# A change to a kernel

A Trainium2 kernel in Tile. Each change is traced through the code before it is run; then its result is given, and at the end why.

## The inputs

From the reference program:

~~~python
D_MODEL = 1024
BATCH = 1
SEQ = 512
DEPTH = 2
GDN_HEADS = 4
GDN_HEAD_DIM = 128
CONV_WIDTH = 4
GDN_CHUNK = 64
DIFF_HEADS = 4
DIFF_QK_DIM = 64
DIFF_V_DIM = 2 * DIFF_QK_DIM
FOX_HEADS = 8
FOX_HEAD_DIM = D_MODEL // FOX_HEADS
D_FF = 4 * D_MODEL
PLE_DIM = 256
ROPE_THETA = 10000.0
Q_BLOCK = 128
EPS = 1e-6
NEG_INF = -1e30
N_EVEN = (DEPTH + 1) // 2
N_ODD = DEPTH // 2
GDN_QK = GDN_HEADS * GDN_HEAD_DIM
GDN_V = GDN_HEADS * GDN_HEAD_DIM
DIFF_Q = DIFF_HEADS * 2 * DIFF_QK_DIM
DIFF_V = DIFF_HEADS * DIFF_V_DIM
EVEN_SPLITS = [3 * GDN_QK, GDN_V, GDN_HEADS, GDN_HEADS, DIFF_Q, DIFF_Q, DIFF_V]
EVEN_IN = sum(EVEN_SPLITS)
EVEN_MIX = GDN_V + DIFF_V
ODD_MIX = FOX_HEADS * FOX_HEAD_DIM
ODD_SPLITS = [ODD_MIX, ODD_MIX, ODD_MIX, ODD_MIX, FOX_HEADS]
ODD_IN = sum(ODD_SPLITS)
kernel_name = 'hybrid_gdn_diffattn_fox_trunk'
_first_inputs = setup_inputs
~~~

The reference program's inputs, by name, type and shape:

~~~text
x: float32 [1, 512, 1024]
p: float32 [2, 1, 512, 256]
positions: int32 [1, 512]
norm_mix: float32 [2, 1024]
norm_mlp: float32 [2, 1024]
norm_final: float32 [1024]
w_in_even: float32 [1, 1024, 3592]
conv_w: float32 [1, 4, 1536]
a_log: float32 [1, 4]
dt_bias: float32 [1, 4]
gdn_norm: float32 [1, 128]
lam_q1: float32 [1, 64]
lam_k1: float32 [1, 64]
lam_q2: float32 [1, 64]
lam_k2: float32 [1, 64]
diff_norm: float32 [1, 128]
w_out_even: float32 [1, 1024, 1024]
w_in_odd: float32 [1, 1024, 4104]
b_forget: float32 [1, 8]
w_out_odd: float32 [1, 1024, 1024]
w_mlp_up: float32 [2, 1024, 4096]
w_mlp_down: float32 [2, 4096, 1024]
w_ple_proj: float32 [2, 256, 1024]
w_ple_gate: float32 [2, 1024, 1024]
~~~

## The kernel

This version passes the check below. Parts that the changes do not touch are left out, as marked.

~~~python
import math
from contextlib import ExitStack
import numpy as np
import concourse.bass as bass
import concourse.tile as tile
from concourse import mybir
from concourse._compat import with_exitstack
F32 = mybir.dt.float32
F32R = mybir.dt.float32r
I32 = mybir.dt.int32
AF = mybir.ActivationFunctionType
ALU = mybir.AluOpType
AX = mybir.AxisListType
PSUM = bass.MemoryType.PSUM
P = 128
T = 512
NT = T // P
D = 1024
KT = D // P
FF = 4096
HA = 4
HB = 4
HC = 8
EPS = 1e-6
BIG = 3.0e38
FMAX = float(np.finfo(np.float32).max)
ROOT_MAX = 1.8446742e19
NEG = -1e30
LAMBDA_INIT = 0.8 - 0.6 * math.exp(-0.3 * 0)
C_Q, C_K, C_V, C_Z, C_BA, C_QB, C_KB, C_VB = 0, 512, 1024, 1536, 2048, 2056, 2568, 3080
R_MIX, R_MLP, R_CONV, R_GDN, R_DIFF, R_ALL = 0, 16, 32, 80, 81, 82
BASE = 16
LEVELS = [16, 32, 64]
C_SEL, C_EYE, C_INV, N_COL = 0, HC, HC + BASE, HC + BASE + 32
TWO_PI = 2.0 * math.pi
def constants():
    r = np.arange(P)
    row, col = r[:, None], r[None, :]
    f = np.float32
    blocks = {"ident": row == col, "le": row <= col, "gt": row > col}
    blocks["minus_base"] = row // BASE == col // BASE
    for b in LEVELS[:-1]:
        blocks[f"mu{b}"] = (row // b % 2 == 0) & (col // b == row // b + 1)
    parts = [np.where(v, f(-1 if k == "minus_base" else 1), f(0)) for k, v in blocks.items()]
    parts.append(np.where(col <= row, f(0), f(NEG)))
    names = list(blocks) + ["cmask"]
# ... lines 47 to 54 left out
CONST_NAMES, CONST = constants()
N_MASK = len(CONST_NAMES)
N_GEN = 3
MM = 3
LAT = 1.4
ABREAST = 2
N_SP = 10
N_ST = 5
N_WARM = 15
class Tensor:
    def __init__(self, tc):
        self.tc, self.time = tc, 0.0
    def matmul(self, out, lhsT, rhs, start, stop):
        self.time += math.prod(rhs.shape[1:]) * (1 if rhs.dtype == F32R else 4) / 2400
        return self.tc.nc.tensor.matmul(out, lhsT=lhsT, rhs=rhs, start=start, stop=stop)
    def transpose(self, out, in_, ident):
        self.time += math.prod(out.shape[1:]) * 2 / 2400
        return self.tc.nc.tensor.transpose(out, in_, ident)
@with_exitstack
def trunk(ctx: ExitStack, tc: tile.TileContext, I, cst, out):
    nc = tc.nc
    V, S, G, PE = nc.vector, nc.scalar, nc.gpsimd, Tensor(tc)
    cp = ctx.enter_context(tc.tile_pool(name="cp", bufs=1))
    smp = ctx.enter_context(tc.tile_pool(name="smp", bufs=10))
    rawp = ctx.enter_context(tc.tile_pool(name="rawp", bufs=3))
    whp = ctx.enter_context(tc.tile_pool(name="whp", bufs=3))
    hlp = ctx.enter_context(tc.tile_pool(name="hlp", bufs=16))
    pmm = ctx.enter_context(tc.tile_pool(name="pmm", bufs=MM, space=PSUM))
    pax = ctx.enter_context(tc.tile_pool(name="pax", bufs=1, space=PSUM))
    def acc():
        return pmm.tile([P, T], F32, tag="mm", name="mm")
    def aux():
        return pax.tile([P, T], F32, tag="ax", name="ax", bufs=2)
    def aux2():
        return pax.tile([P, T], F32, tag="ax2", name="ax2", bufs=6 - MM)
    def hl():
        t = hlp.tile([P, 2, T], F32R, tag="hl", name="hl")
        return t[:, 0, :], t[:, 1, :]
    def small(w, name):
        return smp.tile([P, w], F32, tag=f"sm{w}", name=name)
    def v3(ap):
        return ap.rearrange("p (i c) -> p i c", c=P)
    def mid(ap):
        return ap.unsqueeze(1).broadcast_to([P, NT, P])
    def copy_hi(hi, src):
        S.activation(out=hi, in_=src, func=AF.Copy)
    def sub_lo(lo, src, hi, E=None):
        return (E or V).tensor_tensor(out=lo, in0=src, in1=hi.bitcast(F32), op=ALU.subtract)
    def split(hi, lo, src, E=None):
        copy_hi(hi, src)
        return sub_lo(lo, src, hi, E)
    ones = cp.tile([P, P], F32, name="ones")
    V.memset(ones, 1.0)
    nhalf = cp.tile([P, 16], F32, name="nhalf")
    V.memset(nhalf, -0.5)
    S.activation(out=small(1, "warm"), in_=nhalf[:, 0:1], func=AF.Square)
    gen = cp.tile([P, N_GEN * P], F32, name="gen")
    nc.scalar.dma_start(gen[:, 0:P], cst[:, 0:P])
    ident, m_le, m_gt = (gen[:, j * P:(j + 1) * P] for j in range(3))
    cmask = cp.tile([P, P], F32, name="cmask")
    ccol = cp.tile([P, N_COL], F32, name="ccol")
    xT, shared = [], {}
    cols = cp.tile([P, R_ALL], F32, name="cols")
    rstd_c = cp.tile([P, NT], F32, name="rstd_c")
    def wraw(src, spans, r0):
        raw = rawp.tile([P, 4, 256], F32, tag="raw", name="raw")
        at = 0
        for c0, n in spans:
            nc.sync.dma_start(
                raw[:, :, at:at + n], src[r0:r0 + 4 * P, c0:c0 + n].rearrange("(k p) c -> p k c", p=P))
            at += n
        return raw
    def wsplit(raw, E=None):
        w = whp.tile([P, 2, 4, 256], F32R, tag="whl", name="whl")
        split(w[:, 0], w[:, 1], raw, E)
        return w
    def wload(src, spans, r0=0):
        return [wsplit(wraw(src, spans, r0 + half * 4 * P)) for half in range(2)]
    def gemm_steps(ps, wh, m, act, korder=range(KT)):
        korder = list(korder)
        for j, kt in enumerate(korder):
            w = wh[kt // 4]
            h = w[:, 0, kt % 4, m * P:(m + 1) * P]
            l = w[:, 1, kt % 4, m * P:(m + 1) * P]
            ah, al = act[kt]
            first, last = j == 0, j == len(korder) - 1
            PE.matmul(ps, lhsT=h, rhs=ah, start=first, stop=False)
            PE.matmul(ps, lhsT=l, rhs=ah, start=False, stop=False)
            PE.matmul(ps, lhsT=h, rhs=al, start=False, stop=last)
            yield
    def gemm(*args):
        for _ in gemm_steps(*args):
            pass
    def gemm_tok_steps(ps, wh, act, i):
        for kt in range(KT):
            w = wh[kt // 4]
            ah, al = (a[:, i * P:(i + 1) * P] for a in act[kt])
            PE.matmul(ps, lhsT=ah, rhs=w[:, 0, kt % 4, :], start=kt == 0, stop=False)
            PE.matmul(ps, lhsT=ah, rhs=w[:, 1, kt % 4, :], start=False, stop=False)
            PE.matmul(ps, lhsT=al, rhs=w[:, 0, kt % 4, :], start=False, stop=kt == KT - 1)
            if kt % 2:
                yield
    def gemm_tok(*args):
        for _ in gemm_tok_steps(*args):
            pass
    def narrow_steps(ws, act, pool, tag, bufs):
# ... lines 161 to 165 left out
        yt = pool.tile([P, T], F32, tag=tag, name="narrow_t", bufs=bufs)[0:16]
        S.activation(out=yt, in_=ps[0:16], func=AF.Copy)
# ... lines 168 to 172 left out
        y = pool.tile([P, NT, 8], F32, name="narrow")
        V.tensor_copy(out=y, in_=pv[:, :, 8:16])
        V.tensor_tensor(out=y, in0=pv[:, :, 0:8], in1=y, op=ALU.add)
        return y
    def rsqrt(dst, ss, w, scale, eps=EPS, big=None, V=V):
        t = small(w, "rs_t")
        V.tensor_scalar(out=t, in0=ss, scalar1=scale, scalar2=eps, op0=ALU.mult, op1=ALU.add)
        if big is None:
            G.tensor_tensor(out=dst, in0=t, in1=nhalf[:, 0:w], op=ALU.pow)
            return
        ok = small(w, "rs_ok")
        V.tensor_scalar(out=ok, in0=t, scalar1=big, scalar2=None, op0=ALU.is_lt)
        V.tensor_scalar(out=t, in0=t, scalar1=big, scalar2=None, op0=ALU.min)
        G.tensor_tensor(out=t, in0=t, in1=nhalf[:, 0:w], op=ALU.pow)
        V.tensor_tensor(out=dst, in0=t, in1=ok, op=ALU.mult)
    def norm_tile(k, nrm, wcol):
        hi, lo = hl()
        w = cols[:, wcol + k:wcol + k + 1]
        S.activation(out=hi, in_=xT[k], func=AF.Copy, scale=w)
        V.scalar_tensor_tensor(out=lo, in0=xT[k], scalar=w, in1=hi.bitcast(F32), op0=ALU.mult, op1=ALU.subtract)
        nrm["act"].append((hi, lo))
        if k == 0:
            S.activation(out=nrm["s"], in_=xT[k], func=AF.Square)
        else:
            q = nrm["pool"].tile([P, T], F32, tag="sq", name="sq", bufs=2)
            S.activation(out=q, in_=xT[k], func=AF.Square)
            G.tensor_tensor(out=nrm["s"], in0=nrm["s"], in1=q, op=ALU.add)
    def norm_begin(pool):
        s = pool.tile([P, T], F32, tag="nrm_s", name="nrm_s", bufs=1)
        return {"s": s, "act": [], "pool": pool}
    def norm_sum(nrm):
        ps = aux()
        for i in range(NT):
            PE.matmul(ps[:, i:i + 1], lhsT=nrm["s"][:, i * P:(i + 1) * P], rhs=ones[:, 0:1], start=True, stop=True)
        rsqrt(rstd_c, ps[:, 0:NT], NT, 1.0 / D, big=BIG)
        nrm["diag"] = nrm["pool"].tile([P, T], F32, tag="sq", name="diag", bufs=2)
        V.tensor_tensor(out=v3(nrm["diag"]), in0=mid(ident), in1=rstd_c.broadcast_to([P, NT, P]), op=ALU.mult)
    def norm_spread(nrm):
        pb = aux()
        PE.matmul(pb, lhsT=ones, rhs=nrm["diag"], start=True, stop=True)
        S.activation(out=shared["rstd_b"], in_=pb, func=AF.Copy)
        return nrm["act"]
    def add_x(m, ps):
        V.tensor_tensor(out=xT[m], in0=ps, in1=xT[m], op=ALU.add)
    def even_mixer(act, first, wba):
        w_in = I["w_in_even"][0]
        with ExitStack() as es:
            gp = es.enter_context(tc.tile_pool(name="gp", bufs=1))
            def sp(name):
                return gp.tile([P, T], F32, tag="sp", name=name, bufs=N_SP)
            def st_(name):
                return gp.tile([P, T], F32, tag="st", name=name, bufs=N_ST)
            def dtmp(name):
                return gp.tile([P, T], F32, tag="d", name=name, bufs=3)
            dp = es.enter_context(tc.tile_pool(name="dp", bufs=1, space=bass.MemoryType.DRAM))
            gmask = gp.tile([P, (N_MASK - 4) * P], F32, name="gmask")
            nc.scalar.dma_start(gmask, cst[:, 3 * P:(N_MASK - 1) * P])
            gm = {n: gmask[:, j * P:(j + 1) * P] for j, n in enumerate(CONST_NAMES[3:-1])}
            wbs = gp.tile([P, KT, 16], F32R, name="wbs")
            split(wbs[:, :, 0:8], wbs[:, :, 8:16], wba)
            par = gp.tile([P, 2, HA], F32, name="par")
# ... lines 234 to 236 left out
            def gates():
                ba = yield from narrow_steps(wbs, act, gp, "st", N_ST)
                beta = gp.tile([P, NT, HA], F32, name="beta")
                S.activation(out=beta, in_=ba[:, :, 0:HA], func=AF.Sigmoid)
                y = gp.tile([P, NT, HA], F32, name="y")
                V.tensor_tensor(out=y, in0=ba[:, :, HA:], in1=par[:, 1, :].unsqueeze(1).broadcast_to([P, NT, HA]),
                                op=ALU.add)
                g = gp.tile([P, NT, HA], F32, name="g")
                log1pexp(g, y, [P, NT, HA], gp)
                V.scalar_tensor_tensor(out=g, in0=y, scalar=0.0, in1=g, op0=ALU.max, op1=ALU.add)
                ea = gp.tile([P, HA], F32, name="ea")
# ... lines 248 to 250 left out
                gr = gp.tile([P, 2, NT, HA], F32R, name="gr")
                split(gr[:, 0], gr[:, 1], g)
                m_gtr = gp.tile([P, P], F32R, name="m_gtr")
# ... lines 254 to 260 left out
                cum = gp.tile([P, 2, NT, HA], F32, name="cum")
                V.tensor_copy(out=cum.rearrange("p a i h -> p (a i h)"), in_=pc[:, 0:32])
                eg = gp.tile([P, 3, NT, HA], F32, name="eg")
# ... lines 264 to 270 left out
                ec = gp.tile([P, NT * HA, BASE], F32, name="ec")
# ... lines 272 to 275 left out
                PE.matmul(pe[:, 0:NT * HA * BASE], lhsT=gm["minus_base"], rhs=ecf, start=True, stop=True)
                pe = pe[:, 0:NT * HA * BASE].rearrange("p (n c) -> p n c", c=BASE)
                V.tensor_tensor(out=ec, in0=own, in1=pe, op=ALU.subtract)
                V.tensor_scalar(out=ec, in0=ec, scalar1=0.0, scalar2=None, op0=ALU.min)
                S.activation(out=ec, in_=ec, func=AF.Exp)
                st["ec"] = ec.rearrange("p (i h) c -> p i h c", h=HA)
            def conv_tile(ps, j, name):
                y = gp.tile([P, T], F32, tag="qkv", name=name, bufs=12)
                w = [cols[:, R_CONV + 12 * a + j:R_CONV + 12 * a + j + 1] for a in range(4)]
                S.activation(out=y, in_=ps, func=AF.Copy, scale=w[3])
                for a in (2, 1, 0):
                    d = 3 - a
                    V.scalar_tensor_tensor(out=y[:, d:], in0=ps[:, :T - d], scalar=w[a], in1=y[:, d:],
                                           op0=ALU.mult, op1=ALU.add)
                return y
            def silu(*tiles):
                for y in tiles:
                    S.activation(out=y, in_=y, func=AF.Silu)
            def hcol(name, h):
                return st[name][:, :, h]
            def bc(ap):
                return ap.broadcast_to([P, NT, P])
            def decays(h):
                parts = []
                for a in range(2):
                    b = st_("b").bitcast(F32R)
                    G.tensor_tensor(out=v3(b), in0=mid(m_le), in1=bc(st["gr"][:, a, :, h]), op=ALU.mult)
                    parts.append(b)
                yield 2.0
                et = sp("et")
                pdt = aux()
                for a, b in enumerate(parts):
                    PE.matmul(pdt, lhsT=st["m_gtr"], rhs=b, start=a == 0, stop=a == 1)
                S.activation(out=et, in_=pdt, func=AF.Exp)
                G.tensor_tensor(out=v3(et), in0=v3(et), in1=mid(m_le), op=ALU.mult)
                decay[h] = et
            def small_inverses(pair):
                lc, n = small_l[pair], 2 * NT
                lsc = dp.tile([P // BASE, BASE * n * BASE], F32, tag="lsc", name="lsc", bufs=1)
                nc.scalar.dma_start(lsc.rearrange("b (r n) -> b r n", r=BASE), lc.rearrange("p h i c -> p (h i c)"))
                lb = gp.tile([P, BASE, n, BASE], F32, tag="lb", name="lb", bufs=1)
# ... lines 317 to 319 left out
                yield 10.0
                xc = small_w[pair].rearrange("p h i c -> p (h i) c")
                tmp = gp.tile([P, n, BASE], F32, tag="xt", name="xt", bufs=1)
                for c in range(BASE - 1, 0, -1):
# ... lines 324 to 326 left out
                yield 10.0
                solved.append(pair)
            def gdn_head(h, qT, kT):
                while len(done) < h + 1 - ABREAST or h >= ABREAST and h not in vts:
                    yield 2.0
                if h >= ABREAST:
                    yield from decays(h)
                blk = [slice(i * P, (i + 1) * P) for i in range(NT)]
                pair, sub = h // 2, h % 2
                pg = aux()
                for i in range(NT):
                    PE.matmul(pg[:, blk[i]], lhsT=kT[:, blk[i]], rhs=kT[:, blk[i]], start=True, stop=True)
                pk = aux()
                for i in range(NT):
                    PE.transpose(pk[:, blk[i]], kT[:, blk[i]], ident)
                sq, kk = st_("sqk"), gp.tile([P, 2, NT], F32, tag="kk", name="kk", bufs=ABREAST)
                for i in range(NT):
                    S.activation(out=sq[:, blk[i]], in_=pk[:, blk[i]], func=AF.Square, accum_out=kk[:, 0, i:i + 1])
                kd = sp("kd")
                S.activation(out=kd, in_=pk, func=AF.Copy)
                dg = st_("dg")
                V.tensor_tensor(out=v3(dg), in0=v3(pg), in1=mid(gm["minus_base"]), op=ALU.mult)
                second = pair in small_l
                if not second:
                    small_l[pair] = gp.tile([P, 2, NT, BASE], F32, tag="lc", name="lc", bufs=1)
                    small_w[pair] = gp.tile([P, 2, NT, BASE], F32, tag="xc", name="xc", bufs=2)
                ag, xs = small_l[pair][:, sub], small_w[pair][:, sub]
                V.tensor_reduce(out=ag, in_=dg.rearrange("p (i b c) -> p i c b", i=NT, c=BASE), axis=AX.X, op=ALU.add)
                while h not in decay or "ec" not in st:
                    yield 1.0
                et = decay[h]
                u = sp("u")
                V.tensor_tensor(out=u, in0=pg, in1=et, op=ALU.mult)
                V.tensor_tensor(out=ag, in0=ag, in1=st["ec"][:, :, h, :], op=ALU.mult)
                yield 1.0
# ... lines 362 to 364 left out
                V.reciprocal(out=s, in_=n2)
                V.tensor_tensor(out=s, in0=s, in1=hcol("beta", h), op=ALU.mult)
                V.tensor_tensor(out=xs, in0=eye.unsqueeze(1).broadcast_to([P, NT, BASE]),
                                in1=s.broadcast_to([P, NT, BASE]), op=ALU.mult)
# ... lines 369 to 380 left out
                for i in range(NT):
                    PE.matmul(pq[:, blk[i]], lhsT=kT[:, blk[i]], rhs=qT[:, blk[i]], start=True, stop=True)
                V.tensor_tensor(out=et, in0=pq, in1=et, op=ALU.mult)
                G.tensor_tensor(out=v3(kd), in0=v3(kd), in1=bc(hcol("ekd", h)), op=ALU.mult)
                pq = aux()
                for i in range(NT):
                    PE.transpose(pq[:, blk[i]], qT[:, blk[i]], ident)
                sq, eq = st_("sqq"), kk[:, 1]
                for i in range(NT):
                    S.activation(out=sq[:, blk[i]], in_=pq[:, blk[i]], func=AF.Square, accum_out=eq[:, i:i + 1])
                V.tensor_scalar(out=eq, in0=eq, scalar1=EPS, scalar2=EPS * P, op0=ALU.add, op1=ALU.mult)
                yield 2.0
                while h not in vts or PE.time < vts[h][1]:
                    yield 1.0
                vT = vts[h][0]
                pv = aux()
                for i in range(NT):
                    PE.transpose(pv[:, blk[i]], vT[:, blk[i]], ident)
                vb = vT
                V.tensor_tensor(out=v3(vb), in0=v3(pv), in1=bc(n2), op=ALU.mult)
                yield 2.0
                while pair not in solved:
                    yield 1.0
                x, xc = sp("x"), small_w[pair][:, sub]
                for i in range(NT):
                    G.tensor_tensor(out=x[:, blk[i]].rearrange("p (b c) -> p b c", c=BASE),
                                    in0=xc[:, i, :].unsqueeze(1).broadcast_to([P, P // BASE, BASE]),
                                    in1=gm["minus_base"].rearrange("p (b c) -> p b c", c=BASE), op=ALU.mult)
                yield 2.0
                z = sp("z")
                pz = aux()
                for i in range(NT):
                    PE.transpose(pz[:, blk[i]], x[:, blk[i]], ident)
                S.activation(out=z, in_=pz, func=AF.Copy)
                def half(t, lv, odd):
                    return t.rearrange("p (n two l) -> p n two l", two=2, l=lv)[:, :, odd, :]
                for lv in LEVELS:
                    y, full = st_("yy"), lv == P // 2
                    if not full:
                        ub = st_("ub")
                        G.tensor_tensor(out=v3(ub), in0=v3(u), in1=mid(gm[f"mu{lv}"]), op=ALU.mult)
                        V.memset(half(y, lv, 1), 0.0)
                        ya, rows = half(y, lv, 0), slice(0, P)
                    else:
                        ub, ya, rows = u[0:lv], y[lv:, 0:T // 2], slice(lv, P)
                    py = aux()
                    for i in range(NT):
                        PE.matmul(py[:, i * 64:i * 64 + 64], lhsT=ub[:, blk[i]],
                                  rhs=half(x[0:lv if full else P, blk[i]], lv, 0), start=True, stop=True)
                    S.activation(out=ya, in_=py[rows, 0:T // 2] if full else
                                 py[:, 0:T // 2].rearrange("p (n l) -> p n l", l=lv), func=AF.Copy)
                    yield 1.1
                    pt = aux()
                    for i in range(NT):
                        yb = y[lv:, i * 64:i * 64 + 64] if full else y[:, blk[i]]
                        PE.matmul(pt[0:lv if full else P, i * 64:i * 64 + 64], lhsT=yb, rhs=half(z[rows, blk[i]], lv, 1),
                                  start=True, stop=True)
                    zo = half(z[0:lv if full else P], lv, 1)
                    V.tensor_tensor(out=zo, in0=zo, in1=pt[0:lv if full else P, 0:T // 2].rearrange(
                        "p (n l) -> p n l", l=lv), op=ALU.subtract)
                    yield 1.2
                    if not full:
                        px = aux()
                        for i in range(NT):
                            PE.transpose(px[:, blk[i]], z[:, blk[i]], ident)
                        S.activation(out=half(x, lv, 0), in_=half(px, lv, 0), func=AF.Copy)
                        yield 1.1
                o = u
                state = None
                yield 1.2
                for n in range(NT):
                    vn = gp.tile([P, P], F32, tag="vn", name="vn", bufs=2 * ABREAST)
                    if n:
                        pr = aux()
                        PE.matmul(pr[:, 0:P], lhsT=kT[:, blk[n]], rhs=state, start=True, stop=True)
                        rest = gp.tile([P, P], F32, tag="vn", name="rest", bufs=2 * ABREAST)
                        V.scalar_tensor_tensor(out=rest, in0=pr[:, 0:P], scalar=st["egc"][:, n, h:h + 1],
                                               in1=vb[:, blk[n]], op0=ALU.mult, op1=ALU.subtract)
                        yield 0.8
                    else:
                        rest = vb[:, blk[n]]
                    pn = aux()
                    PE.matmul(pn[:, 0:P], lhsT=z[:, blk[n]], rhs=rest, start=True, stop=True)
                    S.activation(out=vn, in_=pn[:, 0:P], func=AF.Copy, scale=-1.0 if n else 1.0)
                    yield 1.0
                    if n < NT - 1:
                        ps = aux()
                        PE.matmul(ps[:, 0:P], lhsT=kd[:, blk[n]], rhs=vn, start=True, stop=True)
                        new = gp.tile([P, P], F32, tag="state", name="state", bufs=2 * ABREAST)
                        if n:
                            V.scalar_tensor_tensor(out=new, in0=state, scalar=st["egl"][:, n, h:h + 1], in1=ps[:, 0:P],
                                                   op0=ALU.mult, op1=ALU.add)
                        else:
                            V.tensor_copy(out=new, in_=ps[:, 0:P])
                    po = aux()
                    PE.matmul(po[:, 0:P], lhsT=et[:, blk[n]], rhs=vn, start=True, stop=True)
                    if n:
                        pr = aux()
# ... lines 479 to 501 left out
            def diff_values(c):
                w = wload(w_in, [(C_VB + 256 * c, 256)])
                for i in range(NT):
                    ps = acc()
                    yield from gemm_tok_steps(ps[:, 0:256], w, act, i)
                    S.activation(out=vt[i][:, 256 * c:256 * c + 256].bitcast(F32), in_=ps[:, 0:256], func=AF.Copy)
# ... lines 508 to 524 left out
            def values_a(h):
                w = wload(w_in, [(C_V + h * P, 2 * P)])
                for m in range(2):
                    ps = acc()
                    yield from gemm_steps(ps, w, m, act)
                    late.append(conv_tile(ps, 8 + h + m, "vT"))
                silu(*late)
                for m in range(2):
                    vts[h + m] = late[m - 2], PE.time + 4.0 * LAT
                late.clear()
            def project_b(h):
                c = h * P
                w = wload(w_in, [(C_QB + c, P), (C_KB + c, P)])
                qk = []
                for m in range(2):
                    ps = acc()
                    yield from gemm_steps(ps, w, m, act)
                    rot = dtmp("rot")
                    for b in range(4):
                        S.activation(out=rot[32 * b:32 * b + 32], in_=ps[32 * (b ^ 1):32 * (b ^ 1) + 32], func=AF.Copy)
                    a = dtmp("a")
                    cosr, sinr = rope
                    V.tensor_tensor(out=a, in0=ps, in1=cosr, op=ALU.mult)
                    G.tensor_tensor(out=rot, in0=rot, in1=sinr, op=ALU.mult)
                    V.tensor_tensor(out=a, in0=a, in1=rot, op=ALU.add)
                    hi, lo = hl()
                    split(hi, lo, a)
                    qk.append((hi, lo))
                qks[h] = qk, PE.time + 4.0 * LAT
            def project_z(c):
                w = wload(w_in, [(C_Z + 256 * c, 256)])
                pz = []
                for m in range(2):
                    pz.append(acc())
                    yield from gemm_steps(pz[m], w, m, act)
                zt = [dtmp("zt") for _ in range(2)]
                for m in range(2):
                    S.activation(out=zt[m], in_=pz[m], func=AF.Silu)
                for m, t in enumerate(zt):
                    V.tensor_tensor(out=t, in0=t, in1=heads_a[2 * c + m], op=ALU.mult)
                    hi, lo = hl()
                    split(hi, lo, t)
                    heads_o[2 * c + m] = (hi, lo)
            def head_of_b(h):
                while h not in qks or PE.time < qks[h][1] or len(started) < h:
                    yield 1.0
                yield from diff_head(h, qks[h][0], vt, lam[0], gp, heads_o, started, done_b, spawn)
            def tables():
                lam.append(lam_col(gp, st_))
                yield from rope_tables(gp, dtmp, rope)
            def spawn(g, after):
                chains.append([PE.time + after * LAT, g])
            late, small_l, small_w, solved = [], {}, {}, []
            chains, done, done_b, started, heads_a, heads_o = [], [], [], [], [], [None] * (HA + HB)
            qks, vts, decay = {}, {}, {}
            always = lambda: True
            rope, lam = [], []
            vt = [t for _ in range(2) for t in hl()]
            spawn(gates(), 3.0)
            spawn(tables(), 20.0)
            for h in range(HB):
                spawn(head_of_b(h), 50.0)
            def when_b(h):
                return lambda: len(rope) == 2 and len(done_b) >= h - 1
            jobs = {f"a{h}": (always, project_a(h)) for h in range(HA)}
            jobs.update((f"w{h}", (always, values_a(h))) for h in range(0, HA, 2))
            jobs.update((f"v{c}", (always, diff_values(c))) for c in range(2))
            jobs.update((f"b{h}", (when_b(h), project_b(h))) for h in range(HB))
            fill = [jobs[n] for n in "a0 a1 w0 v0 v1 b0 b1 a2 a3 w2 b2 b3".split()]
            fill += [(lambda: len(done) >= 2 and len(done_b) >= 2, project_z(0)), (lambda: len(done) == HA and len(done_b) >= HB, project_z(1))]
            while chains or fill:
                due = [c for c in chains if c[0] <= PE.time]
                free = [f for f in fill if f[0]()]
                if due:
                    c = min(due, key=lambda c: c[0])
                    wait = next(c[1], None)
                    if wait is None:
                        chains.remove(c)
                    else:
                        c[0] = PE.time + wait * LAT
                elif free:
                    if next(free[0][1], "end") == "end":
                        fill.remove(free[0])
                else:
                    PE.time = min(c[0] for c in chains)
            return heads_o
    def log1pexp(dst, y, shape, pool):
        a = pool.tile(shape, F32, name="l1_a")
        V.tensor_scalar(out=a, in0=y, scalar1=-1.0, scalar2=None, op0=ALU.mult)
        V.tensor_tensor(out=a, in0=a, in1=y, op=ALU.min)
        S.activation(out=a, in_=a, func=AF.Exp)
        u = pool.tile(shape, F32, name="l1_u")
        V.tensor_scalar(out=u, in0=a, scalar1=1.0, scalar2=None, op0=ALU.add)
        S.activation(out=dst, in_=u, func=AF.Ln)
        d = pool.tile(shape, F32, name="l1_d")
        V.tensor_scalar(out=d, in0=u, scalar1=-1.0, scalar2=None, op0=ALU.add)
        V.tensor_tensor(out=a, in0=a, in1=d, op=ALU.subtract)
        V.reciprocal(out=u, in_=u)
        V.tensor_tensor(out=a, in0=a, in1=u, op=ALU.mult)
        V.tensor_tensor(out=dst, in0=dst, in1=a, op=ALU.add)
    def lam_col(gp, st_):
# ... lines 626 to 630 left out
        V.tensor_tensor(out=pr, in0=lv[:, 0::2, :], in1=lv[:, 1::2, :], op=ALU.mult)
        sm = gp.tile([P, 2], F32, name="lam_sm")
        V.tensor_reduce(out=sm, in_=pr, axis=AX.X, op=ALU.add)
        S.activation(out=sm, in_=sm, func=AF.Exp)
        lam = gp.tile([P, 1], F32, name="lam")
        V.tensor_tensor(out=lam, in0=sm[:, 1:2], in1=sm[:, 0:1], op=ALU.subtract)
        V.tensor_scalar(out=lam, in0=lam, scalar1=-LAMBDA_INIT, scalar2=None, op0=ALU.add)
        return lam
    def rope_tables(gp, st_, res):
        nf = 32
        posi = gp.tile([P, NT], I32, name="posi")
        nc.scalar.dma_start(posi, I["positions"][0].rearrange("(i p) -> p i", p=P))
        pos = gp.tile([P, NT], F32, name="pos")
        V.tensor_copy(out=pos, in_=posi)
        work = st_("rope").rearrange("p (a i f) -> p a i f", a=4, f=nf)
        ang, k = work[:, 0], work[:, 1]
        V.tensor_tensor(out=ang, in0=pos.broadcast_to([P, NT, nf]),
                        in1=ccol[:, C_INV:C_INV + nf].unsqueeze(1).broadcast_to([P, NT, nf]), op=ALU.mult)
        magic = 1.5 * 2.0 ** 23
        parts = []
        left = TWO_PI
        for bits in (8, 8, 8, 24):
            e = math.floor(math.log2(left)) + 1 - bits
            c = math.floor(left / 2.0 ** e) * 2.0 ** e
            parts.append(c)
            left -= c
        def reduce(dst, a, period, shift):
            V.tensor_scalar(out=k, in0=a, scalar1=1.0 / (TWO_PI * period), scalar2=shift, op0=ALU.mult, op1=ALU.add)
            V.tensor_scalar(out=k, in0=k, scalar1=magic, scalar2=None, op0=ALU.add)
            V.tensor_scalar(out=k, in0=k, scalar1=-magic, scalar2=None, op0=ALU.add)
            for c in parts:
                V.scalar_tensor_tensor(out=dst, in0=k, scalar=-c * period, in1=a, op0=ALU.mult, op1=ALU.add)
                a = dst
        reduce(ang, ang, 4096.0, 0.0)
        turned = []
        lim = 3.14159250259
        for name, shift, r in (("cosr", 0.25, work[:, 2]), ("sinr", 0.0, work[:, 3])):
            reduce(r, ang, 1.0, shift)
            if shift:
                V.tensor_scalar(out=r, in0=r, scalar1=math.pi / 2, scalar2=None, op0=ALU.add)
            V.tensor_scalar(out=r, in0=r, scalar1=lim, scalar2=-lim, op0=ALU.min, op1=ALU.max)
            w = st_("rope_w").rearrange("p (i b f) -> p i b f", i=NT, f=nf)
            S.activation(out=r, in_=r, func=AF.Sin)
            for b in range(4):
                V.tensor_scalar(out=w[:, :, b, :], in0=r, scalar1=1.0 if shift or b % 2 else -1.0, scalar2=None,
                                op0=ALU.mult)
            turned.append((name, w))
        yield 15.0
        for name, w in turned:
            ps = aux()
            for i in range(NT):
                PE.transpose(ps[:, i * P:(i + 1) * P], w[:, i].rearrange("p b f -> p (b f)"), ident)
            t = gp.tile([P, T], F32, name=name)
            S.activation(out=t, in_=ps, func=AF.Copy)
            res.append(t)
    def scores(ps, n, q, k, rows, i, bias=None):
        (qh, ql), (kh, kl) = q, k
        c = slice(i * P, (i + 1) * P)
        PE.matmul(ps[:, 0:n], lhsT=qh[rows, c], rhs=kh[rows, 0:n], start=True, stop=False)
        PE.matmul(ps[:, 0:n], lhsT=ql[rows, c], rhs=kh[rows, 0:n], start=False, stop=False)
        PE.matmul(ps[:, 0:n], lhsT=qh[rows, c], rhs=kl[rows, 0:n], start=False, stop=bias is None)
        if bias is not None:
            PE.matmul(ps[:, 0:n], lhsT=bias[0][:, c], rhs=bias[1][:, 0:n], start=False, stop=True)
        V.tensor_tensor(out=ps[:, c], in0=ps[:, c], in1=cmask, op=ALU.add)
    def diff_head(h, qk, vt, lam, gp, heads, started, done, spawn):
        o = gp.tile([P, T], F32, tag="do", name="do", bufs=2)
        def probs(i):
            n = (i + 1) * P
            pr, cf = [], []
            for m in range(2):
# ... lines 701 to 705 left out
                p = gp.tile([P, T], F32, tag=f"p{m}", name=f"p{m}", bufs=3 - m)
# ... lines 707 to 717 left out
        def values(i, pr):
# ... lines 719 to 722 left out
            at = gp.tile([P, T], F32, tag="at", name="at", bufs=1)
# ... lines 724 to 742 left out
    def diff_norm(h, o, gp, heads, done):
        sq = gp.tile([P, T], F32, tag="at", name="dsq", bufs=1)
        V.tensor_scalar(out=sq, in0=o, scalar1=ROOT_MAX, scalar2=-ROOT_MAX, op0=ALU.min, op1=ALU.max)
        V.scalar_tensor_tensor(out=sq, in0=sq, scalar=1.0 / 256, in1=sq, op0=ALU.mult, op1=ALU.mult)
        ss = small(NT, "dss")
        V.tensor_reduce(out=ss, in_=v3(sq), axis=AX.X, op=ALU.add)
        r = small(NT, "dr")
        rsqrt(r, ss, NT, 256.0 / P, big=FMAX / P)
        V.tensor_tensor(out=v3(o), in0=v3(o), in1=r.broadcast_to([P, NT, P]), op=ALU.mult)
# ... lines 752 to 757 left out
        S.activation(out=hi, in_=pt, func=AF.Copy, scale=w)
        V.scalar_tensor_tensor(out=lo, in0=pt, scalar=w, in1=hi.bitcast(F32), op0=ALU.mult, op1=ALU.subtract)
        heads[HA + h] = (hi, lo)
        done.append(h)
    def project_qk_odd(h, act, between=lambda: None):
        w = wload(I["w_in_odd"][0], [(h * P, P), (D + h * P, P)])
        res = []
        for m in range(2):
            ps = acc()
            gemm(ps, w, m, act)
            res.append(ps)
            if m == 0:
                between()
        return res
    def odd_mixer(act, ahead):
        w_in, rstd_b = I["w_in_odd"][0], shared["rstd_b"]
        with tc.tile_pool(name="fp", bufs=1) as fp:
            wf = fp.tile([P, KT, HC], F32, name="wf")
            nc.scalar.dma_start(wf, w_in[:, 4 * D:4 * D + HC].rearrange("(k p) c -> p k c", p=P))
            wfs = fp.tile([P, KT, 16], F32R, name="wfs")
            split(wfs[:, :, 0:8], wfs[:, :, 8:16], wf)
            bf = fp.tile([P, HC], F32, name="bf")
            nc.scalar.dma_start(bf, I["b_forget"][0:1, :].broadcast_to([P, HC]))
            lf = fp.tile([P, NT, 104], F32, name="lf")
            V.memset(lf, 0.0)
            lhs = [fp.tile([104, T], F32R, name=f"lhs{j}") for j in range(2)]
            rhs = [fp.tile([104, T], F32R, name=f"rhs{j}") for j in range(2)]
            pts = [fp.tile([P, 2, 13, P], F32R, name=f"pt{j}") for j in range(1)]
# ... lines 786 to 793 left out
            call = fp.tile([104, T], F32, name="call")
            def forget():
# ... lines 796 to 798 left out
                lp = fp.tile([P, NT, HC], F32, name="flp")
# ... lines 800 to 810 left out
                ch = fp.tile([104, T], F32R, name="ch")
# ... lines 812 to 817 left out
            def fox_head(h, q, k, vg, gate):
# ... lines 819 to 825 left out
                def probs(i):
# ... lines 827 to 832 left out
                    p = fp.tile([P, T], F32, tag="p", name="p", bufs=3)
# ... lines 834 to 838 left out
                def turned(i, p):
                    pp = aux()
                    for b in range(i + 1):
                        PE.transpose(pp[:, b * P:(b + 1) * P], p[:, b * P:(b + 1) * P], ident)
                    at = slice(i, 4 * i + 1, 3)
                    split(pt2[:, 0, at, :], pt2[:, 1, at, :], v3(pp[:, 0:(i + 1) * P]))
# ... lines 845 to 862 left out
            def project_qk(h):
                qk = []
                for m, ps in enumerate(project_qk_odd(h, act) if h else ahead):
                    t = fp.tile([P, T], F32, tag="t", name="t", bufs=2)
                    if m == 0:
                        V.scalar_tensor_tensor(out=t, in0=ps, scalar=P ** -0.5, in1=rstd_b, op0=ALU.mult, op1=ALU.mult)
                    else:
                        V.tensor_tensor(out=t, in0=ps, in1=rstd_b, op=ALU.mult)
                    qt = fp.tile([P, 2, T], F32R, tag="qk", name="qk", bufs=6)
                    split(qt[:, 0], qt[:, 1], t)
                    qk.append((qt[:, 0], qt[:, 1]))
                return qk
            def project_v(g, between):
                w = wload(w_in, [(2 * D + 256 * g, 256)])
                vg = [(fp.tile([P, NT, P], F32R, tag="vh", name="vh", bufs=4),
                       fp.tile([P, NT, P], F32R, tag="vl", name="vl", bufs=4)) for _ in range(2)]
# ... lines 879 to 888 left out
            def project_gate(w, m):
                ps = acc()
                gemm(ps, w, m, act)
                t = fp.tile([P, T], F32, tag="gate", name="gate", bufs=3)
                V.tensor_tensor(out=t, in0=ps, in1=rstd_b, op=ALU.mult)
                S.activation(out=t, in_=t, func=AF.Sigmoid)
                return t
# ... lines 896 to 903 left out
    def out_proj(w, heads, pool, wcol, korder, between):
        nrm = norm_begin(pool)
        first = not xT
        if first:
            x_all = xp.tile([P, KT, T], F32, name="x_all")
            shared["rstd_b"] = xp.tile([P, T], F32, name="rstd_b")
            xT.extend(x_all[:, k, :] for k in range(KT))
        for c in range(D // 256):
            wh = wload(w, [(256 * c, 256)])
            if first:
                x_in = rawp.tile([P, NT, 256], F32, tag="raw", name="x_in")
# ... lines 915 to 927 left out
    def mlp(layer, act):
        up, down = I["w_mlp_up"][layer], I["w_mlp_down"][layer]
        xs, rstd_b = [], shared["rstd_b"]
        with tc.tile_pool(name="mp", bufs=1) as mp:
            def up_group(g):
                us = []
                for c in range(4):
                    w = wload(up, [(1024 * g + 256 * c, 256)])
                    for m in range(2):
                        ps = acc()
                        gemm(ps, w, m, act)
                        r = mp.tile([P, T], F32, tag="r", name="r", bufs=2)
                        V.scalar_tensor_tensor(out=r, in0=ps, scalar=0.0, in1=rstd_b, op0=ALU.max, op1=ALU.mult)
                        u = mp.tile([P, T], F32, tag="u", name="u", bufs=3)
                        G.tensor_tensor(out=u, in0=r, in1=r, op=ALU.mult)
                        if g % 2:
                            t = mp.tile([P, 2, T], F32R, tag="ul", name="ul", bufs=8)
# ... lines 945 to 950 left out
            def down_group(g, us):
                for c in range(4):
                    w = wload(down, [(256 * c, 256)], r0=1024 * g)
                    for m in range(2):
                        ps = acc()
                        gemm(ps, w, m, us)
                        add_x(2 * c + m, ps)
                        if g == 3:
                            hi, lo = hl()
                            split(hi, lo, xT[2 * c + m])
                            xs.append((hi, lo))
# ... lines 962 to 968 left out
    def p_split(layer, pool):
        pr = pool.tile([P, NT, 256], F32, name="pr")
        nc.scalar.dma_start(pr, I["p"][layer, 0].rearrange("(i p) c -> p i c", p=P))
        parts = []
        for kt in range(2):
            ps = aux()
            for i in range(NT):
                PE.transpose(ps[:, i * P:(i + 1) * P], pr[:, i, kt * P:(kt + 1) * P], ident)
            t = pool.tile([P, 2, T], F32R, name=f"pT{kt}")
            split(t[:, 0], t[:, 1], ps)
            parts.append((t[:, 0], t[:, 1]))
        return parts
    def wproj(layer):
        src = I["w_ple_proj"][layer]
        ws = []
        for c in range(2):
            raw = rawp.tile([P, 2, 512], F32, tag="raw", name="raw")
            nc.sync.dma_start(raw, src[:, 512 * c:512 * c + 512].rearrange("(k p) c -> p k c", p=P))
            w = whp.tile([P, 2, 2, 512], F32R, tag="whl", name="whl")
            split(w[:, 0], w[:, 1], raw)
            ws.append(w)
        return ws
# ... lines 991 to 1006 left out
    def ple(layer, xs, pj, pool):
        nrm = norm_begin(pool)
        for c in range(D // 256):
            wh = wload(I["w_ple_gate"][layer], [(256 * c, 256)])
            for m in range(2):
# ... lines 1012 to 1014 left out
                sg = pool.tile([P, T], F32, tag="sg", name="sg", bufs=2)
# ... lines 1016 to 1020 left out
    def ple_last(layer, xs, pj, pool):
        pj = pj.rearrange("p (i c) t -> p i (c t)", c=2)
        nf = pool.tile([P, D], F32, name="nf")
        nc.scalar.dma_start(nf, I["norm_final"].unsqueeze(0).broadcast_to([P, D]))
        xt = pool.tile([P, NT, D], F32, name="xt")
# ... lines 1026 to 1031 left out
        ot = pool.tile([P, NT, D], F32, name="ot")
        ssq = pool.tile([P, NT, 4], F32, name="ssq")
        part = pool.tile([P, NT], F32, name="part")
        rs = []
        def row_norm(i, hold):
            t, r, ok = small(1, "tf"), small(1, "rf"), small(1, "okf")
            hold(V.tensor_scalar(out=t, in0=ssq[:, i, 3:4], scalar1=part[:, i:i + 1], scalar2=BIG / D, op0=ALU.add,
                                 op1=ALU.min))
            G.tensor_tensor(out=r, in0=t, in1=nhalf[:, 0:1], op=ALU.pow)
            hold(V.tensor_scalar(out=ok, in0=t, scalar1=BIG / D, scalar2=None, op0=ALU.is_lt))
            return r, ok
        def row_factor(r, ok, hold):
            hold(V.tensor_tensor(out=r, in0=r, in1=ok, op=ALU.mult))
        def finish_half(i, half, hold):
            h, r = ot[:, i, 512 * half:512 * half + 512], rs[i][0]
            if half:
                hold(S.activation(out=h, in_=h, func=AF.Copy, scale=r))
            else:
                hold(V.tensor_scalar(out=h, in0=h, scalar1=r, scalar2=None, op0=ALU.mult))
            nc.sync.dma_start(out[0, i * P:(i + 1) * P, 512 * half:512 * half + 512], h)
        for c in range(D // 256):
# ... lines 1053 to 1055 left out
            for i in range(NT):
                ps = acc()
                gemm_tok(ps[:, 0:256], wh, xs, i)
                sg = pool.tile([P, 256], F32, tag="sg", name="sg", bufs=3)
# ... lines 1060 to 1066 left out
                sq = pool.tile([P, 256], F32, tag="sqf", name="sqf", bufs=2)
# ... lines 1068 to 1080 left out
    dnorm = cp.tile([P, 1], F32, name="dnorm")
    with tc.tile_pool(name="ip", bufs=1) as ip:
        xr = [ip.tile([P, D], F32, name=f"xr{i}") for i in range(NT)]
        for i in range(NT):
            nc.sync.dma_start(xr[i], I["x"][0, i * P:(i + 1) * P, :])
        rows = ip.tile([R_ALL, P], F32, name="rows")
        def turn(ps, i, k):
            PE.transpose(ps[:, i * P:(i + 1) * P], xn[i][:, k * P:(k + 1) * P], ident)
        def load_rows():
            for r0, n, src in ((R_MIX, 16, I["norm_mix"].rearrange("l (k p) -> (l k) p", p=P)),
                               (R_MLP, 16, I["norm_mlp"].rearrange("l (k p) -> (l k) p", p=P)),
                               (R_CONV, 48, I["conv_w"][0].rearrange("w (k p) -> (w k) p", p=P)),
                               (R_GDN, 1, I["gdn_norm"]), (R_DIFF, 1, I["diff_norm"])):
                nc.scalar.dma_start(rows[r0:r0 + n, :], src)
        ssx = ip.tile([P, NT], F32, name="ssx")
        xn = [ip.tile([P, D], F32, name=f"xn{i}") for i in range(NT)]
# ... lines 1097 to 1100 left out
        for i in range(NT):
# ... lines 1102 to 1111 left out
            if i == 2:
                ps = acc()
                tc.keep_in_program_order(PE.transpose(ps[:, 0:R_ALL], rows, ident[0:R_ALL, 0:R_ALL]))
                tc.keep_in_program_order(V.tensor_copy(out=cols, in_=ps[:, 0:R_ALL]))
        raws = [wraw(I["w_in_even"][0], [(C_Q, P), (C_K, P)], half * 4 * P) for half in range(2)]
        first = [wsplit(raws[0])]
        wba = cp.tile([P, KT, 8], F32, name="wba")
# ... lines 1119 to 1123 left out
        for k in range(KT):
            if k >= len(turned):
                turned.append(aux2())
                for i in range(NT):
                    turn(turned[k], i, k)
            hi, lo = hl()
            w = cols[:, R_MIX + k:R_MIX + k + 1]
            S.activation(out=hi, in_=turned[k], func=AF.Copy, scale=w)
            V.scalar_tensor_tensor(out=lo, in0=turned[k], scalar=w, in1=hi.bitcast(F32), op0=ALU.mult,
                                   op1=ALU.subtract)
# ... lines 1134 to 1136 left out
        V.tensor_scalar(out=dnorm, in0=cols[:, R_DIFF:R_DIFF + 1], scalar1=1.0 - LAMBDA_INIT, scalar2=None,
                        op0=ALU.mult)
    for layer in range(2):
        if layer == 0:
            heads = even_mixer(act, first, wba)
            w, korder = I["w_out_even"][0], [0, 1, 4, 5, 6, 7, 2, 3]
        else:
            heads = odd_mixer(act, ahead)
            w, korder = I["w_out_odd"][0], range(KT)
        if layer == 0:
            xp = ctx.enter_context(tc.tile_pool(name="xp", bufs=1))
        with ExitStack() as es:
            pool = es.enter_context(tc.tile_pool(name=f"lp{layer}", bufs=1))
            pj = pool.tile([P, KT, T], F32, name="pj")
            with tc.tile_pool(name=f"tp{layer}", bufs=1) as tp:
                pT = p_split(layer, tp)
                act = out_proj(w, heads, pool, R_MLP + KT * layer, korder, lambda f: p_proj(layer, pT, pj, f))
            xs = mlp(layer, act)
            pool = es.enter_context(tc.tile_pool(name=f"qp{layer}", bufs=1))
            if layer == 0:
                nrm = ple(layer, xs, pj, pool)
                ahead = project_qk_odd(0, nrm["act"], lambda: norm_sum(nrm))
                act = norm_spread(nrm)
            else:
                ple_last(layer, xs, pj, pool)
INPUTS = ['x', 'p', 'positions', 'norm_mix', 'norm_mlp', 'norm_final', 'w_in_even', 'conv_w', 'a_log', 'dt_bias',
          'gdn_norm', 'lam_q1', 'lam_k1', 'lam_q2', 'lam_k2', 'diff_norm', 'w_out_even', 'w_in_odd', 'b_forget',
          'w_out_odd', 'w_mlp_up', 'w_mlp_down', 'w_ple_proj', 'w_ple_gate']
def kernel(**inputs):
# ... lines 1166 to 1169 left out
    for name in INPUTS:
        a = np.ascontiguousarray(inputs[name])
        arrays[name] = a
        aps[name] = nc.dram_tensor(name, a.shape, mybir.dt.from_np(a.dtype), kind="ExternalInput").ap()
    arrays["shape_constants"] = CONST
    cst = nc.dram_tensor("shape_constants", CONST.shape, F32, kind="ExternalInput").ap()
    out = nc.dram_tensor("out", (1, T, D), F32, kind="ExternalOutput").ap()
# ... lines 1177 to 1181 left out
~~~

## The check

Each version is built for the chip and then run in the instruction-level simulator with its race detector on. The run must end, and the outputs must be finite and agree with the reference within bounds. A version can fail by a data race, a semaphore race, a deadlock, NaN or inf, wrong values, a read of memory that it has not written, or a refusal by the build. The simulator fills memory that was never written with NaN and refuses most reads of bytes that still belong to an earlier tile. Tile gives a tile its slot at its first write; tiles of one tag take their slots in the order in which the code first writes them, while other ready work may be reordered; a deadlock over slots is found when the kernel is built.

## Change 1, to the kernel above

~~~diff
--- before.py
+++ after.py
@@ -58,8 +58,8 @@
 MM = 3
 LAT = 1.4
 ABREAST = 2
-N_SP = 10
-N_ST = 5
+N_SP = 12
+N_ST = 4
 N_WARM = 15
 class Tensor:
     def __init__(self, tc):
@@ -302,7 +302,7 @@
                     G.tensor_tensor(out=v3(b), in0=mid(m_le), in1=bc(st["gr"][:, a, :, h]), op=ALU.mult)
                     parts.append(b)
                 yield 2.0
-                et = sp("et")
+                et = sp("et") if h < ABREAST else spare[h - ABREAST]
                 pdt = aux()
                 for a, b in enumerate(parts):
                     PE.matmul(pdt, lhsT=st["m_gtr"], rhs=b, start=a == 0, stop=a == 1)
@@ -327,7 +327,7 @@
                 yield 10.0
                 solved.append(pair)
             def gdn_head(h, qT, kT):
-                while len(done) < h + 1 - ABREAST or h >= ABREAST and h not in vts:
+                while h >= ABREAST and (h not in vts or h - ABREAST >= len(spare)):
                     yield 2.0
                 if h >= ABREAST:
                     yield from decays(h)
@@ -342,8 +342,6 @@
                 sq, kk = st_("sqk"), gp.tile([P, 2, NT], F32, tag="kk", name="kk", bufs=ABREAST)
                 for i in range(NT):
                     S.activation(out=sq[:, blk[i]], in_=pk[:, blk[i]], func=AF.Square, accum_out=kk[:, 0, i:i + 1])
-                kd = sp("kd")
-                S.activation(out=kd, in_=pk, func=AF.Copy)
                 dg = st_("dg")
                 V.tensor_tensor(out=v3(dg), in0=v3(pg), in1=mid(gm["minus_base"]), op=ALU.mult)
                 second = pair in small_l
@@ -381,7 +379,13 @@
                 for i in range(NT):
                     PE.matmul(pq[:, blk[i]], lhsT=kT[:, blk[i]], rhs=qT[:, blk[i]], start=True, stop=True)
                 V.tensor_tensor(out=et, in0=pq, in1=et, op=ALU.mult)
-                G.tensor_tensor(out=v3(kd), in0=v3(kd), in1=bc(hcol("ekd", h)), op=ALU.mult)
+                yield 1.0
+                while len(done) < h + 1 - ABREAST:
+                    yield 2.0
+                kd, pk = sp("kd"), aux()
+                for i in range(NT):
+                    PE.transpose(pk[:, blk[i]], kT[:, blk[i]], ident)
+                V.tensor_tensor(out=v3(kd), in0=v3(pk), in1=bc(hcol("ekd", h)), op=ALU.mult)
                 pq = aux()
                 for i in range(NT):
                     PE.transpose(pq[:, blk[i]], qT[:, blk[i]], ident)
@@ -445,6 +449,7 @@
                             PE.transpose(px[:, blk[i]], z[:, blk[i]], ident)
                         S.activation(out=half(x, lv, 0), in_=half(px, lv, 0), func=AF.Copy)
                         yield 1.1
+                spare.append(x)
                 o = u
                 state = None
                 yield 1.2
@@ -574,7 +579,7 @@
                 yield from rope_tables(gp, dtmp, rope)
             def spawn(g, after):
                 chains.append([PE.time + after * LAT, g])
-            late, small_l, small_w, solved = [], {}, {}, []
+            late, small_l, small_w, solved, spare = [], {}, {}, [], []
             chains, done, done_b, started, heads_a, heads_o = [], [], [], [], [], [None] * (HA + HB)
             qks, vts, decay = {}, {}, {}
             always = lambda: True
~~~

### Trace

1. The diff, in order.
- `N_SP` 10 to 12, `N_ST` 5 to 4: slots of tags "sp" and "st", each tile [128, 512] F32, 2048 bytes per partition.
- `decays`: heads 2 and 3 take `spare[h - ABREAST]` as `et` in place of a new "sp" tile.
- `gdn_head`: the opening gate no longer waits on `done`. It waits, for h >= 2, on `vts` and `spare`.
- The early `kd` tile and its copy are removed.
- After `et` is finished: `yield 1.0`, a `done` gate, a second transpose of kT into an aux bank, and `kd` written by VectorE from PSUM.
- `spare.append(x)` after the level loop. `spare` is created beside `solved`.

2. Space. "sp" grows by 2 tiles and "st" shrinks by 1, a net 2048 bytes per partition. The full total cannot be formed, since several tiles lie in left-out lines.

3. Does "sp" still fit? Heads 0 and 1 hold et, u, kd, x, z each: 10. Head 2 adds u2 (its et is an earlier x) and head 3 adds u3: 12. `while len(done) < h + 1 - ABREAST` makes kd2 wait for one finished head. That frees et, u, kd, z of that head: 8 remain, and kd2, x2, z2 make 11. kd3 waits for two finished heads: 4 more leave, giving 7, then 10. Even with both old `u` tiles kept for `heads_a`, the count reaches 12. "sp" closes at its constant.

4. Does "st" fit in 4? Two `b` tiles live across `yield 2.0` in `decays`. A neighbour head in its levels holds yy and ub, giving 4. A neighbour in its first block holds sqk and dg, giving 4. Two simultaneous `decays` give 4. Left-out lines of gates and narrow_steps may take more. The printed uses close at 4.

5. Is the borrowed x still needed? The last printed read of x is the `half(x[...], lv, 0)` operand at lv = 64, before `spare.append(x)`. The new `S.activation(out=et, in_=pdt, func=AF.Exp)` overwrites the whole tile, and Tile orders it behind that read, because it is the same tile object. Can head 3 receive x2? Head 2 reaches its levels only when pair 1 is in `solved`, which needs head 3 past its own start, hence `len(spare) >= 2` already. So the two spares are x0 and x1, in either order. The borrowing is sound.

6. The new `kd`. The transposes read kT, which `pr` reads later, so kT is alive. `V.tensor_tensor(out=v3(kd), in0=v3(pk), in1=bc(hcol("ekd", h)), ...)` has one PSUM input and one SBUF input. The Trainium skill (PSUM page) allows at most one tensor input from PSUM for VectorE, so this is legal. The old pair, a ScalarE copy followed by a GpSimd product, gives the same product. Whether left-out lines touched `kd` between is not visible.

7. Python-level progress. Head 2 waits for `solved`, which needs head 3's first part. Head 3 needs spare >= 2, supplied by heads 0 and 1, which never wait on heads 2 or 3. The printed gates form no cycle.

8. What else did the old opening gate hold back? It kept at most ABREAST = 2 heads inside the function. Tags counted by that number are kk (`bufs=ABREAST`), vn and state (`2 * ABREAST`), and lc (1). vn and state are written after the moved `done` gate, so two heads at most. lc of pair 1 is written after pair 0's `small_inverses` has been emitted, since spare >= 1 implies pair 0 solved. kk remains: it is first written by `accum_out=kk[:, 0, i:i + 1]`, in the first block, before the moved gate.

9. How long does kk live? `eq = kk[:, 1]` is filled from the squares of q and then turned into `(eq + EPS) * EPS * P`. No printed line reads it before the recurrence, and lines 479 to 501, the end of the head, are left out. Such a per-token epsilon has a use in the output norm there. Under that reading kk0 and kk1 stay occupied until the ends of heads 0 and 1.

10. Suppose head 2 enters after `spare.append` of head 0 and before head 0 ends. `pg = aux()` and `pk = aux()` take the two banks of tag "ax" (`bufs=2`) and PE fills them. The reader of pk2 is the Square with its accumulator in kk2, and kk2 needs kk0 or kk1 released. pg2 is released by dg and u2. Can that bank break the wait? The next aux tile of head 0 (`pn`, `ps`, `po`) cannot use it: dg is first written behind sqk in tag "st", and sqk's first write is that same Square.

11. Head 2 goes on, however. u2 needs no kk. After it come n2 and s from kk2's sums (lines partly left out), then `pq = aux()`, multiplied into et2 without kk2. Behind the moved gate nothing more is emitted until a head is done. So head 2 alone leaves no bank working while kk2 waits.

12. Add head 3, admitted at `len(spare) >= 2`. Its pk3 is read by a Square into kk3, which also needs a kk release. With heads 0 and 1 both unfinished, pg2 and pk2 occupy both "ax" banks, waiting on kk2, and pk3 waits behind them. Heads 0 and 1 still need aux banks for `pn` and `po` before their ends, and tiles of one tag are first written in code order. Then kk waits on the tail, the tail on a bank, and the bank on kk: a closed cycle. Reordering of ready work cannot open it, since each member waits on data or a slot.

13. Is that overlap emitted? Head 2 needs `vts[2]`, from job w2, tenth in `fill`. Each job is about 10 units of PE.time, so w2 ends beyond 100 plus chain work. Heads 0 and 1 wait through two `yield 10.0` steps (28 units), the levels (about 13) and the recurrence (10 or more), with further yields left out. The two moments lie in the same region and printed lines do not separate them. If w2 comes later than both ends, kk never has three live tiles and all steps above close.

14. Weighing. Values, operands, "sp" and the borrowed x hold. The exposed place is kk with two slots, while its first write has lost the `done` gate and pk holds an aux bank until that write. Which order is emitted rests partly on left-out yields. The changed gate has effect only where heads overlap, and that is where the cycle can form. A slot deadlock found at build is the leading forecast, with a pass close behind.

Verdict before the run: it deadlocks (chance of passing: 42 in 100).

### Result

The version deadlocked.

~~~text
DeadlockException: Deadlock detected!
Tile sqk_492 (needed by I-494, InstActivation from kernel.py::344) is waiting for a slot of tag 'st' of pool 'gp' (bufs=4); all of that tag's slots are held by b_474, b_476, b_478, b_480.
Tile ax_506 (needed by I-507, InstMatmult from kernel.py::69) is waiting for a slot of tag 'ax' (without tag= or offset=, a tile's tag is its name) of pool 'pax' (bufs=2); all of that tag's slots are held by ax_482, ax_487.
Tile whl_1398 (needed by I-1399, InstActivation from kernel.py::100) is waiting for a slot of tag 'whl' (without tag= or offset=, a tile's tag is its name) of pool 'whp' (bufs=3); all of that tag's slots are held by whl_1153, whl_1159, whl_1392.
Tile raw_1922 (needed by I-1923, InstDMACopy from kernel.py::123) is waiting for a slot of tag 'raw' (without tag= or offset=, a tile's tag is its name) of pool 'rawp' (bufs=3); all of that tag's slots are held by raw_1395, raw_1707, raw_1713.
Tile mm_1322 (needed by I-1323, InstMatmult from kernel.py::69) is waiting for a slot of tag 'mm' (without tag= or offset=, a tile's tag is its name) of pool 'pmm' (bufs=3); all of that tag's slots are held by mm_1032, mm_1069, mm_1162.
If the tiles on a line above must be live at the same time, raise bufs= for their tag or give some of them another tag.
  line 1182, in kernel: with tile.TileContext(nc) as tc:
~~~

## Trying a fix

The first line puts all four "st" slots in the hands of b_474, b_476, b_478 and b_480, while sqk_492 waits at the Square. Two `decays` chains have each written two `b` tiles and stopped at `yield 2.0`. Then a head emits `pg` and `pk`, very likely ax_482 and ax_487. The Square that reads `pk` needs sqk_492, and `dg`, which reads `pg`, comes behind it in "st". The `b` readers need `pdt`, so slots and banks close a ring. `N_ST` 5 to 4 set it off. A repair can emit the `b` tiles with their matmuls; moving the yield first does this and keeps four slots. The same slip may stand at `kk`: head 2 may open while heads 0 and 1 hold both slots, so four are the safe count.

~~~diff
--- before.py
+++ after.py
@@ -297,4 +297,5 @@
                 return ap.broadcast_to([P, NT, P])
             def decays(h):
+                yield 2.0
                 parts = []
                 for a in range(2):
@@ -302,5 +303,4 @@
                     G.tensor_tensor(out=v3(b), in0=mid(m_le), in1=bc(st["gr"][:, a, :, h]), op=ALU.mult)
                     parts.append(b)
-                yield 2.0
                 et = sp("et") if h < ABREAST else spare[h - ABREAST]
                 pdt = aux()
@@ -340,5 +340,5 @@
                 for i in range(NT):
                     PE.transpose(pk[:, blk[i]], kT[:, blk[i]], ident)
-                sq, kk = st_("sqk"), gp.tile([P, 2, NT], F32, tag="kk", name="kk", bufs=ABREAST)
+                sq, kk = st_("sqk"), gp.tile([P, 2, NT], F32, tag="kk", name="kk", bufs=2 * ABREAST)
                 for i in range(NT):
                     S.activation(out=sq[:, blk[i]], in_=pk[:, blk[i]], func=AF.Square, accum_out=kk[:, 0, i:i + 1])
~~~

No `b` tile now outlives its segment, so nothing emitted between a `b` and its reader can take the last bank. In the levels each head keeps one "st" tile, `yy`, over a yield. Four `kk` tiles cover all heads for 64 bytes more, before padding. `decays` stays a generator. The risks are the space total, 2048 bytes above the passing kernel plus this, and another tag counted for two heads in left-out lines. A pass is more likely than not. Chance of passing: 70 in 100.

The patched version passed the check.

The run shows that the two changes together let the build finish with `N_ST = 4`; the patched version was not run on a chip. The message names "st" and "ax", so the change that emits the `b` tiles beside their matmuls is the one that removes the reported ring. The patch cures the fault. It gives up the pause between the GpSimd products and their matmuls. Keeping `N_ST = 5` is another possible repair, but it takes 2048 bytes more per partition. The `kk` hunk rests on left-out readers of `eq`, was not tested alone and is not proven.

## Why change 1 failed

The rule that decides the case comes from the check's description: a tile takes its slot at its first write, and tiles of one tag are first written in code order. So a `b` tile held across a yield can wait on a bank whose reader comes later in "st". Before the change the fifth slot went to `sqk`, the Squares ran, and `pk` gave up its bank.

On a chip. The build stops while the instructions are being ordered, so no program exists and nothing reaches a chip.

The trace in hindsight. The outcome was forecast rightly but by a wrong cause: steps 9 to 12 built a cycle on `kk` with heads 2 and 3, while the message names "st" and "ax" and no `kk` tile.

Step 4 is false: "The printed uses close at 4." Two paused `decays` hold 4, and the `sqk` needed to release `pk` makes 5. The step set one `decays` beside a neighbour's first block, and two `decays` by themselves. It never set two `decays` beside a first block, and it left out the two "ax" banks.

Steps 9, 12 and 13 rested on left-out lines or on timing that the printed lines do not settle. The end of step 13, that all steps above close if `kk` never has three live tiles, is false, because the "st" cycle needs no third `kk` tile. Step 14 repeats the error by naming `kk` as the exposed place. The patched version raised the slots of `kk` together with the cure.

To carry over. When a tag loses a slot, count its tiles held across each `yield` and add the next tile whose first write must happen before a shared PSUM bank is released. Follow that bank to the instruction that would free the held tiles.
